# Precomputing the combined w_up weights in DRAM with paced copy and accumulate DMAs, and loading them in the up-projection pairs

A Trainium2 kernel in Tile, reviewed for correctness before it was run.

## The reference

~~~python
import jax, jax.numpy as jnp
from jax import lax
import numpy as np
D_MODEL = 1024
BATCH = 1
SEQ = 1024
DEPTH = 1
DEC_BATCH = 1
DEC_SEQ = 32
PAST_LEN = 512
CHUNK = 64
WINDOW = 128
WIN_CHUNKS = WINDOW // CHUNK
HEAD_DIM = 64
N_HEADS = D_MODEL // HEAD_DIM
N_KV_HEADS = 4
GROUP = N_HEADS // N_KV_HEADS
Q_DIM = N_HEADS * HEAD_DIM
KV_DIM = N_KV_HEADS * HEAD_DIM
CONV_DIM = D_MODEL
CONV_WIDTH = 3
N_MEM = 256
MEM_HEADS = 4
MEM_HEAD_DIM = 64
MEM_DIM = MEM_HEADS * MEM_HEAD_DIM
D_FF = 4 * D_MODEL
EPS = 1e-6
ATTN_SCALE = HEAD_DIM ** -0.5
MEM_SCALE = MEM_HEAD_DIM ** -0.5
IN_COLS = Q_DIM + 2 * KV_DIM + 3 * CONV_DIM + 2 * D_MODEL
SPLITS = (Q_DIM, Q_DIM + KV_DIM, Q_DIM + 2 * KV_DIM, Q_DIM + 2 * KV_DIM + CONV_DIM,
          Q_DIM + 2 * KV_DIM + 2 * CONV_DIM, Q_DIM + 2 * KV_DIM + 3 * CONV_DIM,
          Q_DIM + 2 * KV_DIM + 3 * CONV_DIM + D_MODEL)
kernel_name = 'hybrid_chunk_stream_swa_sink_shortconv_step'
def rms_norm(x, g):
    xf = x.astype(jnp.float32)
    y = xf * lax.rsqrt(jnp.mean(xf * xf, axis=-1, keepdims=True) + EPS)
    return (y * g.astype(jnp.float32)).astype(x.dtype)
def alibi_slopes():
    return jnp.exp2(-8.0 * jnp.arange(1, N_HEADS + 1, dtype=jnp.float32) / N_HEADS)
def sink_softmax(s, sink):
    m = jnp.maximum(jnp.max(s, axis=-1, keepdims=True), sink)
    p = jnp.exp(s - m)
    return p / (jnp.sum(p, axis=-1, keepdims=True) + jnp.exp(sink - m))
def window_attn_prompt(q, k, v, sink):
    B, S = q.shape[0], q.shape[1]
    nb = S // CHUNK
    J = (WIN_CHUNKS + 1) * CHUNK
    pad = ((0, 0), (WIN_CHUNKS * CHUNK, 0), (0, 0), (0, 0))
    kp = jnp.pad(k, pad).reshape(B, nb + WIN_CHUNKS, CHUNK, N_KV_HEADS, HEAD_DIM)
    vp = jnp.pad(v, pad).reshape(B, nb + WIN_CHUNKS, CHUNK, N_KV_HEADS, HEAD_DIM)
    kb = jnp.concatenate([kp[:, j:j + nb] for j in range(WIN_CHUNKS + 1)], axis=2)
    vb = jnp.concatenate([vp[:, j:j + nb] for j in range(WIN_CHUNKS + 1)], axis=2)
    qb = q.reshape(B, nb, CHUNK, N_KV_HEADS, GROUP, HEAD_DIM)
    s = jnp.einsum('bnqkgd,bnjkd->bnkgqj', qb, kb, preferred_element_type=jnp.float32) * ATTN_SCALE
    qpos = jnp.arange(S, dtype=jnp.int32).reshape(nb, CHUNK)
    kpos = (jnp.arange(nb, dtype=jnp.int32)[:, None] - WIN_CHUNKS) * CHUNK + jnp.arange(J, dtype=jnp.int32)[None, :]
    dist = jnp.abs(qpos[:, :, None] - kpos[:, None, :]).astype(jnp.float32)
    slopes = alibi_slopes().reshape(N_KV_HEADS, GROUP)
    bias = -slopes[None, None, :, :, None, None] * dist[None, :, None, None, :, :]
    valid = (kpos >= 0)[None, :, None, None, None, :]
    s = jnp.where(valid, s + bias, jnp.finfo(jnp.float32).min)
    sk = sink.astype(jnp.float32).reshape(N_KV_HEADS, GROUP)[None, None, :, :, None, None]
    p = sink_softmax(s, sk)
    o = jnp.einsum('bnkgqj,bnjkd->bnqkgd', p.astype(v.dtype), vb)
    return o.reshape(B, S, Q_DIM)
def window_attn_sample(q, k_new, v_new, k_cache, v_cache, sink):
    Bd, n = q.shape[0], q.shape[1]
    rows = k_cache.shape[1]
    kk = jnp.concatenate([k_cache, k_new], axis=1)
    vv = jnp.concatenate([v_cache, v_new], axis=1)
    qg = q.reshape(Bd, n, N_KV_HEADS, GROUP, HEAD_DIM)
    s = jnp.einsum('bqkgd,bjkd->bkgqj', qg, kk, preferred_element_type=jnp.float32) * ATTN_SCALE
    qpos = PAST_LEN + jnp.arange(n, dtype=jnp.int32)
    kpos = PAST_LEN - rows + jnp.arange(rows + n, dtype=jnp.int32)
    dist = jnp.abs(qpos[:, None] - kpos[None, :]).astype(jnp.float32)
    slopes = alibi_slopes().reshape(N_KV_HEADS, GROUP)
    s = s - slopes[None, :, :, None, None] * dist[None, None, None]
    sk = sink.astype(jnp.float32).reshape(N_KV_HEADS, GROUP)[None, :, :, None, None]
    p = sink_softmax(s, sk)
    o = jnp.einsum('bkgqj,bjkd->bqkgd', p.astype(vv.dtype), vv)
    return o.reshape(Bd, n, Q_DIM)
def memory_kv(mem, g_mem, w_ckv):
    kv = rms_norm(mem, g_mem) @ w_ckv
    mk, mv = jnp.split(kv, 2, axis=-1)
    B = mem.shape[0]
    return (mk.reshape(B, N_MEM, MEM_HEADS, MEM_HEAD_DIM), mv.reshape(B, N_MEM, MEM_HEADS, MEM_HEAD_DIM))
def trunk_layer(x, attn_core, conv_left, mem_k, mem_v, g_mix, w_in, conv_w, w_attn_out, w_conv_out,
                w_mix_out, g_cross, w_cq, w_co, g_mlp, w_up, w_down):
    B, n = x.shape[0], x.shape[1]
    h = rms_norm(x, g_mix)
    z = h @ w_in
    q, k, v, ch, cb, cc, ga, gb = jnp.split(z, SPLITS, axis=-1)
    q = q.reshape(B, n, N_HEADS, HEAD_DIM)
    k = k.reshape(B, n, N_KV_HEADS, HEAD_DIM)
    v = v.reshape(B, n, N_KV_HEADS, HEAD_DIM)
    a = attn_core(q, k, v) @ w_attn_out
    u = cc * ch
    up = jnp.concatenate([conv_left, u], axis=1)
    conv = up[:, 0:n] * conv_w[0]
    for j in range(1, CONV_WIDTH):
        conv = conv + up[:, j:j + n] * conv_w[j]
    bo = (cb * conv) @ w_conv_out
    x = x + (jax.nn.sigmoid(ga) * a + jax.nn.sigmoid(gb) * bo) @ w_mix_out
    hc = rms_norm(x, g_cross)
    cq = (hc @ w_cq).reshape(B, n, MEM_HEADS, MEM_HEAD_DIM)
    s = jnp.einsum('bqhd,bmhd->bhqm', cq, mem_k, preferred_element_type=jnp.float32) * MEM_SCALE
    p = jax.nn.softmax(s, axis=-1)
    co = jnp.einsum('bhqm,bmhd->bqhd', p.astype(mem_v.dtype), mem_v).reshape(B, n, MEM_DIM)
    x = x + co @ w_co
    hm = rms_norm(x, g_mlp)
    x = x + jnp.square(jax.nn.relu(hm @ w_up)) @ w_down
    return x, k, v, up[:, -(CONV_WIDTH - 1):]
def setup_inputs(seed: int = 0) -> dict:
    key = jax.random.key(seed)
    ks = jax.random.split(key, 24)
    f32 = jnp.float32
    win_rows = min(WINDOW, PAST_LEN)
    def nrm(k, shape, scale):
        return jax.random.normal(k, shape, f32) * scale
    def gain(k, shape):
        return 1.0 + 0.05 * jax.random.normal(k, shape, f32)
    return {
        'x_prompt': nrm(ks[0], (BATCH, SEQ, D_MODEL), 1.0),
        'x_sample': nrm(ks[1], (DEC_BATCH, DEC_SEQ, D_MODEL), 1.0),
        'mem_prompt': nrm(ks[2], (BATCH, N_MEM, D_MODEL), 1.0),
        'cache_attn_k': nrm(ks[3], (DEPTH, DEC_BATCH, win_rows, N_KV_HEADS, HEAD_DIM), 1.0),
        'cache_attn_v': nrm(ks[4], (DEPTH, DEC_BATCH, win_rows, N_KV_HEADS, HEAD_DIM), 1.0),
        'state_conv': nrm(ks[5], (DEPTH, DEC_BATCH, CONV_WIDTH - 1, CONV_DIM), 1.0),
        'cache_mem_k': nrm(ks[6], (DEPTH, DEC_BATCH, N_MEM, MEM_HEADS, MEM_HEAD_DIM), 1.0),
        'cache_mem_v': nrm(ks[7], (DEPTH, DEC_BATCH, N_MEM, MEM_HEADS, MEM_HEAD_DIM), 1.0),
        'norm_mix_g': gain(ks[8], (DEPTH, D_MODEL)),
        'w_in': nrm(ks[9], (DEPTH, D_MODEL, IN_COLS), D_MODEL ** -0.5),
        'conv_w': nrm(ks[10], (DEPTH, CONV_WIDTH, CONV_DIM), CONV_WIDTH ** -0.5),
        'attn_sink': nrm(ks[11], (DEPTH, N_HEADS), 0.5),
        'w_attn_out': nrm(ks[12], (DEPTH, Q_DIM, D_MODEL), Q_DIM ** -0.5),
        'w_conv_out': nrm(ks[13], (DEPTH, CONV_DIM, D_MODEL), CONV_DIM ** -0.5),
        'w_mix_out': nrm(ks[14], (DEPTH, D_MODEL, D_MODEL), D_MODEL ** -0.5),
        'norm_cross_g': gain(ks[15], (DEPTH, D_MODEL)),
        'norm_mem_g': gain(ks[16], (DEPTH, D_MODEL)),
        'w_cq': nrm(ks[17], (DEPTH, D_MODEL, MEM_DIM), D_MODEL ** -0.5),
        'w_ckv': nrm(ks[18], (DEPTH, D_MODEL, 2 * MEM_DIM), D_MODEL ** -0.5),
        'w_co': nrm(ks[19], (DEPTH, MEM_DIM, D_MODEL), MEM_DIM ** -0.5),
        'norm_mlp_g': gain(ks[20], (DEPTH, D_MODEL)),
        'w_up': nrm(ks[21], (DEPTH, D_MODEL, D_FF), D_MODEL ** -0.5),
        'w_down': nrm(ks[22], (DEPTH, D_FF, D_MODEL), 0.5 * D_FF ** -0.5),
        'norm_final_g': gain(ks[23], (D_MODEL,)),
    }
def reference(x_prompt, x_sample, mem_prompt, cache_attn_k, cache_attn_v, state_conv, cache_mem_k, cache_mem_v,
              norm_mix_g, w_in, conv_w, attn_sink, w_attn_out, w_conv_out, w_mix_out, norm_cross_g, norm_mem_g,
              w_cq, w_ckv, w_co, norm_mlp_g, w_up, w_down, norm_final_g):
    xp = x_prompt
    xs = x_sample
    prompt_rows = min(WINDOW, xp.shape[1])
    kp_l, vp_l, cp_l, mkp_l, mvp_l = [], [], [], [], []
    ks_l, vs_l, cs_l = [], [], []
    for l in range(DEPTH):
        sink = attn_sink[l]
        shared = (norm_mix_g[l], w_in[l], conv_w[l], w_attn_out[l], w_conv_out[l], w_mix_out[l],
                  norm_cross_g[l], w_cq[l], w_co[l], norm_mlp_g[l], w_up[l], w_down[l])
        mk, mv = memory_kv(mem_prompt, norm_mem_g[l], w_ckv[l])
        zero_left = jnp.zeros((xp.shape[0], CONV_WIDTH - 1, CONV_DIM), xp.dtype)
        xp, kp, vp, cpst = trunk_layer(xp, lambda q, k, v: window_attn_prompt(q, k, v, sink),
                                       zero_left, mk, mv, *shared)
        kp_l.append(kp[:, -prompt_rows:])
        vp_l.append(vp[:, -prompt_rows:])
        cp_l.append(cpst)
        mkp_l.append(mk)
        mvp_l.append(mv)
        kc, vc = cache_attn_k[l], cache_attn_v[l]
        xs, kn, vn, csst = trunk_layer(xs, lambda q, k, v: window_attn_sample(q, k, v, kc, vc, sink),
                                       state_conv[l], cache_mem_k[l], cache_mem_v[l], *shared)
        ks_l.append(kn)
        vs_l.append(vn)
        cs_l.append(csst)
    y_prompt = rms_norm(xp, norm_final_g)
    y_sample = rms_norm(xs, norm_final_g)
    return (y_prompt, y_sample,
            jnp.stack(kp_l), jnp.stack(vp_l), jnp.stack(cp_l), jnp.stack(mkp_l), jnp.stack(mvp_l),
            jnp.stack(ks_l), jnp.stack(vs_l), jnp.stack(cs_l))
_drawn_inputs = setup_inputs
def setup_inputs(seed=0):
    import zlib
    import numpy as np
    out = dict(_drawn_inputs(seed))
    spreads = {}
    factors = {'attn_sink': 6.201, 'norm_cross_g': 8.0}
    for name, (base, spread) in spreads.items():
        noise = np.random.default_rng([zlib.crc32(name.encode()), seed]).standard_normal(out[name].shape)
        drawn = base * np.exp(spread * noise) if base else spread * noise
        out[name] = __import__('jax').numpy.asarray(drawn.astype(out[name].dtype))
    for name, factor in factors.items():
        out[name] = (out[name] * factor).astype(out[name].dtype)
    return out
~~~

## The kernel before

This version passed the check below.

Parts that the change does not touch are left out, as marked.

~~~python
from contextlib import ExitStack
import numpy as np
import concourse.bass as bass
import concourse.tile as tile
from concourse import mybir
from concourse._compat import with_exitstack
from concourse.masks import make_identity
F32 = mybir.dt.float32
F32R = mybir.dt.float32r
AF = mybir.ActivationFunctionType
ALU = mybir.AluOpType
AX = mybir.AxisListType
PSUM = bass.MemoryType.PSUM
DRAM = bass.MemoryType.DRAM
P = 128
D = 1024
NT = 1056
NPR = 1024
CH = [(0, 384), (384, 384), (768, 288)]
NF = 8
KV = 4
EPS = 1e-6
NCT = 6
G_MIX, G_CROSS, G_MEM, G_MLP, G_FIN = 0, 8, 16, 24, 32
# ... lines 25 to 28 left out
NPARAM = 100
@with_exitstack
def hybrid_step(ctx: ExitStack, tc: tile.TileContext, io):
    nc = tc.nc
    act, dve, pool_e, pe, sp = nc.scalar, nc.vector, nc.gpsimd, nc.tensor, nc.sync
    uid = [0]
    def nm(s):
        uid[0] += 1
        return f"{s}_{uid[0]}"
    def opened(name, **kw):
        cm = tc.tile_pool(name=name, **kw)
# ... lines 40 to 42 left out
    misc = ctx.enter_context(tc.tile_pool(name="misc", bufs=1))
    wp = ctx.enter_context(tc.tile_pool(name="wp", bufs=3))
    tp = ctx.enter_context(tc.tile_pool(name="tp", bufs=1))
    ps_cm, ps = opened("ps", bufs=1, space=PSUM)
    dram = ctx.enter_context(tc.tile_pool(name="dram", bufs=1, space=DRAM))
    ga_pool = ctx.enter_context(tc.tile_pool(name="ga", bufs=3))
    prm = misc.tile([P, NPARAM], F32, name="prm")
    ident = misc.tile([P, P], F32, name="ident")
    ones = misc.tile([P, 1], F32, name="ones")
    ones_r = misc.tile([P, P], F32R, name="ones_r")
    nsink = misc.tile([P, 20], F32, name="nsink")
    def col(j):
        return prm[:, j : j + 1]
    def spill(name):
        return [dram.tile([P, NF, n], F32, name=f"{name}{c}") for c, (_, n) in enumerate(CH)]
    ao_d, bc_d, m1_d = spill("ao_d"), spill("bc_d"), spill("m1_d")
    xn_d = [dram.tile([P, NF, n], F32, name=f"xn_d{c}") for c, (_, n) in enumerate(CH[:2])]
    op_d = {k: dram.tile([P, 16, 384], F32, name=f"{k}_d") for k in ("b11", "b12", "b21", "b22", "n1", "n3", "t2", "n4")}
    hid2_d = dram.tile([P, 2, 16, 288], F32, name="hid2_d")
    wsum_d = [dram.tile([4, 2, P, 1024], F32, name=f"wsum_d{q}") for q in range(4)]
    sg_d = spill("sg_d")
    mk_d = dram.tile([2, P, 256], F32, name="mk_d")
    mv_d = dram.tile([2, P, 256], F32, name="mv_d")
    def pin(ins):
        return tc.keep_in_program_order(ins)
    def acc_tile(shape):
        return ps.tile(shape, F32, tag="acc", bufs=n_acc, name=nm("acc"))
    n_acc = 3
    def tmp(n, dt=F32):
        return tp.tile([P, n], dt, tag="ct", bufs=NCT, name=nm("ct"))
    def slot(pool, tag, n, dt=F32R, bufs=None):
        return pool.tile([P, n], dt, tag=tag, bufs=bufs, name=nm(tag))
    plan, worder, kept = [], [], {}
    def item(fn, *keys):
        plan.append((fn, keys))
        worder.extend(keys)
    LOOK = 2
    STOP = ("stop",)
    ready = []
    wpos = [0]
    def split(hi, lo, src):
        act.copy(hi, src)
        dve.tensor_sub(lo, src, hi.bitcast(F32))
    def weight(key):
        name, *at = key
        if name in ("w_down", "w_sum"):
            q, j, t = at
            return wsum_d[q][j, t] if name == "w_sum" else io[name][q, j, t]
        src = io[name]
        for j in at:
            src = src[j]
        return src
    fetched = []
    def fetch_w():
        raw = wp.tile([P, 1024], F32, tag="wr", bufs=2, name=nm("wr"))
        sp.dma_start(raw, weight(worder[wpos[0] + len(fetched)]))
        fetched.append(raw)
    def issue_w():
        if not fetched:
            fetch_w()
        raw = fetched.pop(0)
        key = worder[wpos[0]]
        hi = wp.tile([P, 1024], F32R, tag="wh", name=nm("wh"))
        lo = wp.tile([P, 1024], F32R, tag="wl", name=nm("wl"))
        if kept.get(key) is not None:
            sp.dma_start(lo.bitcast(F32), kept[key])
            act.copy(hi, raw)
        else:
            split(hi, lo, raw)
            if key in kept:
                kept[key] = dram.tile([P, 1024], F32, name=nm("wl_d"))
                sp.dma_start(kept[key], lo.bitcast(F32))
        ready.append((worder[wpos[0]], (hi, lo)))
        wpos[0] += 1
    def next_w(key):
        while len(ready) <= LOOK and wpos[0] < len(worder) and worder[wpos[0]] is not STOP:
            issue_w()
        k, w = ready.pop(0)
        assert k == key, (k, key)
        return w
    def run():
# ... lines 124 to 126 left out
    def gemm(out, w, acts):
        wh, wl = w
        for k, (hi, lo) in enumerate(acts):
            a = slice(k * P, k * P + P)
            pe.matmul(out, wh[:, a], hi, start=(k == 0), stop=False)
            pe.matmul(out, wh[:, a], lo, start=False, stop=False)
            pe.matmul(out, wl[:, a], hi, start=False, stop=(k == len(acts) - 1))
    def gemm_tok(a, ws, acts, cols):
        for k in range(NF):
            wh, wl = ws[k // 4]
            s = slice((k % 4) * 256, (k % 4) * 256 + 256)
            hi, lo = acts[k]
            pe.matmul(a, hi[:, cols], wh[:, s], start=(k == 0), stop=False)
            pe.matmul(a, lo[:, cols], wh[:, s], start=False, stop=False)
            pe.matmul(a, hi[:, cols], wl[:, s], start=False, stop=(k == NF - 1))
    BLOCKS = [[0, 128, 256], [0, 128, 256], [0, 128, 160]]
    R, RC = [None] * 3, [None] * 3
    accs = [None] * 3
    xacc = [None]
    def xacc_tile():
        xacc[0] = tp.tile([P, 1056], F32, tag="xacc", name=nm("xacc"))
        return xacc[0]
    def stats_col(accs, blocks, rcol):
        nb = len(blocks)
        pq = ps.tile([P, nb], F32, tag="pt", bufs=2, name=nm("pq"))
        for j, b in enumerate(blocks):
            for i, acc in enumerate(accs):
                pe.matmul(pq[:, j : j + 1], acc[:, b : b + P], ones, start=(i == 0), stop=(i == len(accs) - 1))
        v, s, y, t = (misc.tile([P, nb], F32, tag=x, bufs=2, name=nm(x)) for x in ("st_v", "st_s", "st_y", "st_t"))
        dve.tensor_scalar(v, pq, 1.0 / D, EPS, op0=ALU.mult, op1=ALU.add)
        act.activation(s, v, AF.Sqrt)
        dve.reciprocal(y, s)
        dve.tensor_mul(t, v, y)
        dve.tensor_mul(t, t, y)
        dve.tensor_scalar(t, t, -0.5, 1.5, op0=ALU.mult, op1=ALU.add)
        dve.tensor_mul(rcol, y, t)
    def stats_row(blocks, n, rcol):
        pr = ps.tile([P, n], F32, tag="pt", bufs=2, name=nm("pr"))
        dh, dl = tmp(n, F32R), tmp(n, F32R)
        for j, b in enumerate(blocks):
            s, r, eye = slice(j * P, b + P), rcol[:, j : j + 1], ident[:, j * P - b :]
            act.mul(dh[:, s], eye, r)
            dve.scalar_tensor_tensor(dl[:, s], eye, r, dh[:, s].bitcast(F32), op0=ALU.mult, op1=ALU.subtract)
# ... lines 170 to 172 left out
    def chunk_col(c):
        RC[c] = misc.tile([P, 3], F32, tag=f"rc{c}", name=nm("rc"))
        stats_col(accs[c], BLOCKS[c], RC[c])
    def chunk_row(c):
        n = CH[c][1]
        R[c] = misc.tile([P, n], F32, tag=f"R{c}", name=nm("R"))
        act.copy(R[c], stats_row(BLOCKS[c], n, RC[c]))
    def chunk_stats(c):
        chunk_col(c)
        chunk_row(c)
    def square_acc(x, f, c, on_pool=False):
# ... lines 184 to 188 left out
        if on_pool:
            pool_e.tensor_tensor(sq, x, x, op=ALU.mult)
        else:
            act.activation(sq, x, AF.Square)
        if f:
            pool_e.tensor_tensor(acc, acc, sq, op=ALU.add)
    def scaled_split(hi, lo, x, g):
        act.mul(hi, x, col(g))
        dve.scalar_tensor_tensor(lo, x, col(g), hi.bitcast(F32), op0=ALU.mult, op1=ALU.subtract)
    x_cm, xpool = opened("xpool", bufs=16)
    kv_cm, kvp = opened("kv", bufs=1)
    st_cm, st = opened("start", bufs=1, side="right")
    def raw_tile(dt=F32):
        return st.tile([P, NF * 384], dt, tag="raw", bufs=3, name=nm("raw"))
    xg = [[None] * NF for _ in CH]
    def norm_x():
        pool_e.memset(ones, 1.0)
        warm = misc.tile([P, 1], F32, name="warm")
        act.activation(warm, ones, AF.Sqrt)
        act.copy(ones_r, ones.to_broadcast([P, P]))
        make_identity(nc, ident)
        raws = []
        halves = [slice(0, 512), slice(512, 1024)]
        def load_w():
            raw = wp.tile([P, 1024], F32, tag="wr", bufs=2, name=nm("wr"))
            act.dma_start(prm, io["params"])
            fetched.append(raw)
            return [lambda h=h: sp.dma_start(raw[:, h], weight(worder[0])[:, h]) for h in halves]
        def load_x(first):
            for c, (o, n) in enumerate(CH):
                raw = raw_tile()[:, : NF * n].rearrange("p (f t) -> p f t", f=NF)
                for h in range(4):
                    sp.dma_start(raw[:, 2 * h : 2 * h + 2], io[f"x{c}"][:, 2 * h : 2 * h + 2])
                    if first:
                        first.pop(0)()
                    if (c, h) in ((0, 3), (1, 1)):
                        fetch_w()
                raws.append(raw)
        def first_w():
            raw, hi, lo = fetched.pop(0), *(wp.tile([P, 1024], F32R, tag=t, name=nm(t)) for t in ("wh", "wl"))
# ... lines 229 to 231 left out
        def parts(c, fs):
            for f in fs:
                xg[c][f] = (slot(xpool, f"X{c}", CH[c][1]), slot(xpool, f"X{c}", CH[c][1]))
                scaled_split(*xg[c][f], raws[c][:, f], G_MIX + f)
        def column(c):
            a, b = accs[c]
# ... lines 238 to 240 left out
        def squares(c):
            n = CH[c][1]
            sums = []
            for e, h in ((dve, 0), (pool_e, 4)):
                acc = st.tile([P, n], F32, tag=f"sum{h}", bufs=2 - h // 4, name=nm("sum"))
                for f in range(h, h + 4):
                    sq = acc if f == h else tmp(n)
                    act.activation(sq, raws[c][:, f], AF.Square)
                    if f > h:
                        e.tensor_tensor(acc, acc, sq, op=ALU.add)
                sums.append(acc)
            accs[c] = sums
        turn = ps.tile([P, P], F32, tag="pt", bufs=2, name=nm("pt"))
# ... lines 254 to 294 left out
    mrc = st.tile([P, 2], F32, name="mrc")
    mr = st.tile([P, 256], F32, name="mr")
    macc = st.tile([P, 256], F32, name="macc")
# ... lines 298 to 333 left out
    A = {}
    def open_att():
        closed(st_cm)
        A["cm"], A["pool"] = opened("att", bufs=1, reuse_waits="tile", side="right")
        C["pool"], C["bufs"] = A["pool"], 1
        for i in range(2):
# ... lines 340 to 346 left out
        C["cvt"] = A["pool"].tile([P, 4, 4], F32, name="cvt")
        do_KS(0)
        do_KS_rest(0)
    def at_tile(shape, dt, tag, bufs=1):
        pool = kvp if tag in ("kt", "VS", "QA", "QB", "QC") else A["pool"]
        return pool.tile(shape, dt, tag=tag, bufs=bufs, name=nm(tag))
# ... lines 353 to 432 left out
    class Unit:
        def __init__(self, kv, p):
            self.kv, self.p, self.sample = kv, p, p == 8
        def scores(self):
# ... lines 437 to 452 left out
            sc = ps.tile([P, G, 256], F32, tag="s", name=nm("sc"))
# ... lines 454 to 478 left out
        def turn(self):
            self.parts = []
            nkt = self.nk // P
            for t in range(nkt):
                pt = ps.tile([P, self.G * P], F32, tag="pt", bufs=2, name=nm("pt"))
# ... lines 484 to 490 left out
        def values(self):
            w = 32 if self.sample else P
            o = ps.tile([P, 4, w], F32, tag="o", name=nm("o"))
# ... lines 494 to 505 left out
    def conv_emit(which, f):
        if which == "C":
            cst["t2", f] = []
        if which == "H":
            u = cst["u", f] = C["pool"].tile([P, 1060], F32, tag="u", bufs=C["bufs"], name=nm("u"))
            pool_e.memset(u[:, 0:2], 0.0)
            pool_e.tensor_copy(u[:, 1026:1028], prm[:, STATE0 + 2 * f : STATE0 + 2 * f + 2])
        def emit(c, a):
# ... lines 514 to 523 left out
            elif which == "H":
                u, t = cst["u", f], dict(cst["t2", f])[c]
                dve.tensor_mul(u[:, 2 + o : 2 + o + npr], a[:, :npr], t[:, :npr])
                if n > npr:
                    dve.tensor_mul(u[:, 1028:1060], a[:, npr:], t[:, npr:])
                    cvt = C["cvt"]
                    pool_e.tensor_copy(cvt[:, f % 4, 0:2], u[:, 1024:1026])
                    pool_e.tensor_copy(cvt[:, f % 4, 2:4], u[:, 1058:1060])
                    g = {1: 2, 3: 2, 7: 4}.get(f)
                    if g:
                        sp.dma_start(io["o_conv"][:, f + 1 - g : f + 1], cvt[:, f % 4 + 1 - g : f % 4 + 1])
            else:
                b = cst["b", f, c]
# ... lines 537 to 539 left out
    def conv_taps(f, c):
# ... lines 541 to 546 left out
        for j in (1, 2):
            dve.scalar_tensor_tensor(s, u[:, o + j : o + j + m], col(CONV0 + 8 * j + f), s, op0=ALU.mult, op1=ALU.add)
        b = cst["b", f, c] = tmp(n)
        pool_e.tensor_tensor(b[:, :npr], s[:, :npr], R[c][:, :npr], op=ALU.mult)
        if n > npr:
            pool_e.tensor_tensor(b[:, npr:], s[:, npr + 2 :], R[c][:, npr:], op=ALU.mult)
    G = {}
    def gate_slot(c, f):
# ... lines 555 to 605 left out
    def sum_parts(j, t):
        s = [io["w_down"][q, j, t] for q in range(4)]
        d = [wsum_d[q][j, t] for q in range(4)]
        copies = [lambda to=to, x=x: pin(sp.dma_start(to, x)) for to, x in ((d[3], s[3]), (d[2], s[0]), (d[0], s[0]), (d[1], s[1]))]
        def add(to, x):
            return lambda: pin(pool_e.dma_start(to, x, accum_op=ALU.add, max_dma_last_dim=4096))
        return copies, [[add(d[3], s[2]), add(d[2], s[2])], [add(d[0], d[3]), add(d[1], d[3])], [add(d[1], s[0])]]
    sums = [sum_parts(j, t) for j in range(4) for t in range(2)]
    copies = [x for c, _ in sums for x in c]
    adds = [x for s in range(len(sums) + 2) for ph in (2, 1, 0) if 0 <= s - ph < len(sums) for x in sums[s - ph][1][ph]]
    for kv, starts in enumerate([(0, 1, 2, 4, 5, 6, 8, 9, 10)] * 3 + [(0, 1, 2, 3, 4, 5, 6, 7, 8)]):
        base = (0, 12, 23, 34)[kv]
        units = [Unit(kv, p) for p in range(9)]
        for unit, k in zip(units, starts):
            at(base + k + 3, unit.values)
        for unit, k in zip(units, starts):
            at(base + k, unit.scores)
        for unit, k in zip(units, starts):
            at(base + k + 2, unit.turn)
        if kv < 3:
# ... lines 626 to 636 left out
    for i, h in enumerate(h for stage in hosts for h in stage):
        extras = [(c, e) for c in range(2) for e in events.get(3 * i + c + 1, [])]
        pre = events.get(3 * i, [])
        if h[0] == "Q":
            fn, key = do_Q(h[1], h[2], extras), qt(h[1], h[2])
        elif h[0] == "K":
            fn, key = do_K(h[1], extras), ("w_in", 8 + h[1])
        else:
            fn, key = do_in(h, extras), ("w_in", in_col(h))
        item(lambda w, fn=fn, pre=pre: ([e() for e in pre], fn(w)), key)
    assert max(events) < 48
    S = {}
    def open_s():
        closed(A["cm"])
        S["pw_cm"], S["pw"] = opened("pw", bufs=1, reuse_waits="tile")
        S["cv_cm"], C["pool"] = opened("cv", bufs=1, reuse_waits="tile", side="right")
        C["bufs"] = 2
        C["cvt"] = C["pool"].tile([P, 4, 4], F32, name="cvt")
        S["xk_cm"], S["xk"] = opened("xk", bufs=1, reuse_waits="tile", side="right")
        PW["pool"] = S["pw"]
        lt()
        PW["pool"].tile([P, 384], F32, tag="s1", bufs=2, name=nm("s1"))
        for tag in ("wl2", "wh2"):
            PW["pool"].tile([P, 1024], F32R, tag=tag, name=nm(tag))
    PW = {}
    def lt(n=384):
        return PW["pool"].tile([P, n], F32, tag="lt", bufs=PW.get("lt", 4), name=nm("lt"))
    xk = {}
    xr = {}
    def x_raw(k):
        if k == 0:
            two = [at_tile([P, NT], F32R, t, 2).bitcast(F32) for t in ("KSh", "KSl")]
        elif k == 1:
            two = [C["pool"].tile([P, 1060], F32, tag="u", name=nm("u")), at_tile([P, 4, 256], F32, "bias").rearrange("p h k -> p (h k)")]
        else:
            two = [S["xk"].tile([P, 768], F32, tag="xk", bufs=4, name=nm("xk")) for _ in range(2)]
        xr[k] = b12, b22, b11, b21 = [t[:, a : a + 384] for t in two for a in (0, 384)]
        for t, c, f in ((b12, 1, k), (b22, 1, k + 4), (b11, 0, k), (b21, 0, k + 4)):
            sp.dma_start(t, io[f"x{c}"][:, f])
    def x_sums(k):
        b12, b22, b11, b21 = xr.pop(k)
        g, g4 = col(G_MIX + k), col(G_MIX + k + 4)
        act.mul(b12, b12, g)
# ... lines 680 to 687 left out
    def x_split(k, *kinds):
        for kind in kinds:
            x = xr.pop((kind, k))
            if kind == "N4":
                hi, lo = slot(xpool, "X1", 384), slot(xpool, "X1", 384)
            else:
                hi, lo = (S["tk"].tile([P, 384], F32R, tag="tk", bufs=24, name=nm("tk")) for _ in range(2))
            xk[kind, k] = hi, lo
            act.copy(hi, x)
            if kind in ("T2", "N1"):
                dve.tensor_sub(lo, x, hi.bitcast(F32))
            else:
                pool_e.tensor_tensor(lo, x, hi.bitcast(F32), op=ALU.subtract)
    raws, wset = {}, {}
    def pair_fetch(key, src1, src2):
        r1 = wp.tile([P, 1024], F32, tag="wr", bufs=2, name=nm("wr"))
        r2 = PW["pool"].tile([P, 1024], F32, tag="wr2", bufs=2, name=nm("wr2"))
        sp.dma_start(r1, src1)
        sp.dma_start(r2, src2)
        raws[key] = [r1, r2]
    def pair_issue(key, which):
        if which == 4 and len(raws[key]) == 2:
            pair_sums(key)
        src = {1: 0, 2: 1, 3: 2, 4: 3}[which]
        if which == 2:
            hi, lo = (PW["pool"].tile([P, 1024], F32R, tag=t, name=nm(t)) for t in ("wh2", "wl2"))
        else:
            hi, lo = (wp.tile([P, 1024], F32R, tag=t, name=nm(t)) for t in ("wh", "wl"))
        split(hi, lo, raws[key][src])
        wset[key, which] = (hi, lo)
    def pair_sums(key):
        r1, r2 = raws[key]
        a, b = slice(0, 512), slice(512, 1024)
        s31 = PW["pool"].tile([P, 1024], F32, tag="s31", name=nm("s31"))
        s24 = PW["pool"].tile([P, 1024], F32, tag="s24", name=nm("s24"))
        side = dve if key[0] == "x" else pool_e
        side.tensor_tensor(s31[:, b], r2[:, a], r2[:, b], op=ALU.add)
        pool_e.tensor_tensor(s24[:, a], r1[:, a], s31[:, b], op=ALU.add)
        pool_e.tensor_tensor(s24[:, b], r1[:, b], s24[:, a], op=ALU.add)
        side.tensor_tensor(s31[:, a], r1[:, a], r2[:, a], op=ALU.add)
        raws[key] += [s31, s24]
    def product(acc, w, half, acts, start):
        wh, wl = w
        for k, (hi, lo) in enumerate(acts):
            a = slice(512 * half + k * P, 512 * half + k * P + P)
            pe.matmul(acc, wh[:, a], hi, start=(start and k == 0), stop=False, skip_group_check=True)
            pe.matmul(acc, wh[:, a], lo, start=False, stop=False, skip_group_check=True)
            pe.matmul(acc, wl[:, a], hi, start=False, stop=(k == 3), skip_group_check=True)
    def resume():
        if worder[wpos[0]] is STOP:
            wpos[0] += 1
        issue_w()
    XP = [(("b", 4), ("b", 5))]
    XP += [((w, f), (w, f + 1)) for f in (2, 4, 6) for w in "CHB"]
    XP += [(("b", 6), ("b", 7))] + [(("a", f), ("a", f + 1)) for f in (0, 2, 4, 6)]
    LATE = 3
    xs1, xemit = {}, {}
    def x_fetch(i):
        if i < len(XP):
            pair_fetch(("x", i), *(io["w_in"][in_col(t)] for t in XP[i]))
    def x_issue(i, which):
        if i < len(XP):
            pair_issue(("x", i), which)
        elif which != 2:
            resume()
    def x_w(i, which):
        return wset[("x", i), which]
    x11, x21, x22 = (lambda k: xg[0][k]), (lambda k: xg[0][k + 4]), (lambda k: xg[1][k + 4])
    def x_put(i, half, c, v):
        tile = XP[i][half]
        if (i, half) not in xemit:
            xemit[i, half] = in_emit(tile)
        if tile[0] == "B":
            conv_taps(tile[1], c)
        xemit[i, half](c, v)
    def x_p1(i):
        A = acc_tile([P, 384])
        product(A, x_w(i, 1), 0, [x11(k) for k in range(4)], True)
        s1 = xs1[i] = PW["pool"].tile([P, 384], F32, tag="s1", bufs=2, name=nm("s1"))
        act.copy(s1, A)
        return A
    def x_p2(i, A):
        product(A, x_w(i, 1), 1, [x21(k) for k in range(4)], False)
        x_put(i, 0, 0, A)
    def x_c2(i, half):
        if i >= len(XP) - LATE:
            return
        a = ps.tile([P, CH[2][1]], F32, tag="pt", bufs=2, name=nm("pa"))
        gemm(a, x_w(i, 1 + half), xg[2])
        x_put(i, half, 2, a)
    def x_pair(i, after, early=0):
        t2, n1, n3, n4 = ([xk[kind, k] for k in range(4)] for kind in ("T2", "N1", "N3", "N4"))
        if not early:
            A = x_p1(i)
        after("B11")
        B, Cc = (acc_tile([P, 384]) for _ in range(2))
        product(B, x_w(i, 4), 0, t2, True)
        s1 = xs1.pop(i)
        u2 = lt()
        dve.tensor_sub(u2, B, s1)
# ... lines 788 to 795 left out
        if not early:
            x_c2(i, 0)
        after("W1")
        product(Cc, x_w(i, 4), 1, [x22(k) for k in range(4)], False)
        after("W4")
        dve.tensor_sub(u2, Cc, u2)
        x_put(i, 0, 1, u2)
        product(B, x_w(i, 2), 1, n4, False)
        after("W3")
        h21 = lt()
        dve.tensor_sub(h21, B, s1)
        x_put(i, 1, 0, h21)
        if early < 2:
            x_c2(i, 1)
        after("W2")
    def x_steps(i):
        if i == 0:
            todo = {"B11": lambda: x_issue(1, 4), "W4": lambda: x_issue(1, 3), "W2": lambda: [x_issue(1, 2), x_fetch(2), x_issue(2, 1)]}
        elif i == 1:
            todo = {"W4": lambda: x_issue(2, 4), "W3": lambda: x_issue(2, 3), "W2": lambda: x_issue(2, 2)}
        else:
            todo = {f"W{k}": lambda k=k: x_issue(i + 1, k) for k in (1, 4, 3, 2)}
            todo["B11"] = lambda: x_fetch(i + 1)
        def after(what):
            todo.get(what, lambda: None)()
            if what == "B11" and XP[i][0][0] == "a" and "cv_cm" in S:
                closed(S.pop("r2_cm"))
                closed(S.pop("cv_cm"))
                G["pool"] = ctx.enter_context(tc.tile_pool(name="gb", bufs=5, reuse_waits="tile", side="right"))
        return after
    def x_start():
        x_issue(0, 4)
        A = x_p1(0)
        x_issue(0, 3)
        x_c2(0, 0)
        x_p2(0, A)
        x_issue(1, 1)
        x_c2(0, 1)
        A = x_p1(1)
        x_p2(1, A)
        x_c2(1, 0)
    def s_begin():
        closed(kv_cm)
        S["tk_cm"], S["tk"] = opened("tk", bufs=1, reuse_waits="tile")
# ... lines 840 to 853 left out
    def open_r2():
        closed(S.pop("xk_cm"))
        S["r2_cm"], r2 = opened("r2", bufs=1, reuse_waits="tile", side="right")
        for c, (_, n) in enumerate(CH):
            R2.append(r2.tile([P, n], F32, tag=f"r2{c}", name=nm("r2")))
            act.activation(R2[c], R[c], AF.Square)
    for i in range(len(XP)):
        item(lambda i=i: x_pair(i, x_steps(i), {0: 2, 1: 1}.get(i, 0)))
        if i == 0:
            item(open_r2)
    Y = {}
# ... lines 865 to 873 left out
    def open_y(*_):
        closed(S["pw_cm"])
        closed(S["tk_cm"])
        Y["pool"] = ctx.enter_context(tc.tile_pool(name="ypool", bufs=16, reuse_waits="tile", side="right"))
    todo = []
    def loads(n):
        for dst, src, c, k in [todo.pop(0) for _ in range(min(n, len(todo)))]:
            load_split(dst, src, c, k)
    def do_attn_out(f, chunks, steps):
        def fn(w):
            for c in chunks:
                n = CH[c][1]
                a = acc_tile([P, n])
                gemm(a, w, aop[c])
                t = tmp(n)
                dve.tensor_mul(t, a, sg[c][f])
                sp.dma_start(m1_d[c][:, f], t)
                for at, e in steps:
                    if at == c:
                        e()
        return fn
    item(open_y)
    item(lambda: todo.extend((aop, ao_d, c, k) for c in range(3) for k in range(NF)))
    last = [t for pair in XP[len(XP) - LATE :] for t in pair]
    for t in last:
        item(do_in(t, [(2, lambda: loads(4))], (2,)), ("w_in", in_col(t)))
    for f in range(4):
        chunks = range(3) if f else (0, 1)
        item(do_attn_out(f, chunks, []), ("w_attn_out", f))
    for f in range(4, NF):
        item(do_attn_out(f, (0,), []), ("w_attn_out", f))
    item(lambda: todo.extend((bcp, bc_d, 0, k) for k in range(NF)))
    for f in (0, 4, 5, 6, 7):
        item(do_attn_out(f, (2,), [(2, lambda: loads(2))]), ("w_attn_out", f))
    item(lambda: todo.extend((bcp, bc_d, 2, k) for k in range(NF)))
    for f in range(4, NF):
        item(do_attn_out(f, (1,), [(1, lambda: loads(2))]), ("w_attn_out", f))
    run()
    todo.extend((bcp, bc_d, 1, k) for k in range(NF))
    closed(x_cm)
    xacc_tile()
    mpool = ctx.enter_context(tc.tile_pool(name="mpool", bufs=16, reuse_waits="tile"))
# ... lines 916 to 920 left out
    def mslot(n):
        return mpool.tile([P, 384], F32R, tag="M", name=nm("M"))[:, :n]
# ... lines 923 to 926 left out
    def do_conv_out(c, f):
        def fn(w):
# ... lines 929 to 931 left out
            t = cr.tile([P, n], F32, tag="sgl", bufs=3, name=nm("sgl"))
# ... lines 933 to 936 left out
            if c == 0:
                loads(1)
            (dve if f == NF - 1 else pool_e).tensor_tensor(t, t, t1, op=ALU.add)
            mg[c][f] = (mslot(n), mslot(n))
            split(*mg[c][f], t)
        return fn
    def do_mix(c, f):
        def fn(w):
            n = CH[c][1]
            xt = cr.tile([P, n], F32, tag="xt", bufs=3, name=nm("xt"))
            sp.dma_start(xt, io[f"x{c}"][:, f])
            a = acc_tile([P, n])
            gemm(a, w, mg[c])
# ... lines 950 to 955 left out
    def mem_key(src, tag, bufs=1):
        t = cr.tile([P, 256], F32, tag="mkr", bufs=1, name=nm("mkr"))
        for e in range(2):
            sp.dma_start(t[64 * e : 64 * e + 64], src)
        hi = cr.tile([P, 256], F32R, tag=f"{tag}h", bufs=bufs, name=nm("mkh"))
        lo = cr.tile([P, 256], F32R, tag=f"{tag}l", bufs=bufs, name=nm("mkl"))
        split(hi, lo, t)
        return hi, lo
    def mem_val(src, tag):
        t = cr.tile([P, 256], F32, tag="mkr", bufs=1, name=nm("mvr"))
        sp.dma_start(t, src)
        v = cr.tile([P, 4, 2, 64], F32R, tag=tag, name=nm("mv"))
        s3 = t.rearrange("p (h d) -> p h d", h=4)
        act.copy(v[:, :, 0], s3)
        dve.tensor_sub(v[:, :, 1], s3, v[:, :, 0].bitcast(F32))
        return v
# ... lines 972 to 975 left out
    def mem_load_s():
        svals.extend(mem_val(io["cmem_v"][j], f"sv{j}") for j in range(2))
    qc, co = {}, [[None, None] for _ in CH]
    def do_cq(c, j):
        def fn(w):
# ... lines 981 to 985 left out
            for e in range(2):
                own, other = slice(64 * e, 64 * e + 64), slice(64 - 64 * e, 128 - 64 * e)
                q = yslot(c)
                act.copy(q[own], t[own])
                dve.tensor_sub(q[other], t[own], q[own].bitcast(F32))
                qc[2 * j + e, c] = q
        return fn
    class Cross:
        def __init__(self, c, h):
            self.c, self.h, self.sample = c, h, h == 4
        def scores(self):
            c, h = self.c, self.h
            if self.sample:
                self.n, G = 32, 4
                keys = [mem_key(io["cmem_k"][i], "sk", 2) for i in range(4)]
                q = [qc[i, c][:, 160:288] for i in range(4)]
            else:
                self.n = min(CH[c][1], NPR - CH[c][0])
                G = self.n // P
# ... lines 1005 to 1007 left out
            sc = ps.tile([P, G, 256], F32, tag="s", name=nm("sc"))
# ... lines 1009 to 1011 left out
            stl = cr.tile([P, G, 256], F32, tag="S", bufs=2, name=nm("S"))
            nmx, den, rec = (cr.tile([P, G], F32, tag=t, bufs=2, name=nm(t)) for t in ("nmx", "den", "rec"))
# ... lines 1014 to 1020 left out
        def turn(self):
            self.parts = []
            G = self.G
            for t in range(2):
                pt = ps.tile([P, G, P], F32, tag="pt", bufs=2, name=nm("pt"))
# ... lines 1026 to 1028 left out
                ph = cr.tile([P, G, w], F32R, tag=f"PTh{t}", name=nm("PTh"))
                pl = cr.tile([P, G, w], F32R, tag=f"PTl{t}", name=nm("PTl"))
                split(ph, pl, pt[:, :, P - w :])
                self.parts.append((ph, pl))
        def values(self):
            c = self.c
# ... lines 1035 to 1037 left out
            o = ps.tile([P, P if self.sample else self.n], F32, tag="o", name=nm("o"))
            runs = [(h, slice(32 * h, 32 * h + 32)) for h in range(4)] if self.sample else [(self.h, slice(0, self.n))]
            for h, cols in runs:
                for t, (ph, pl) in enumerate(self.parts):
                    v = vals[t][:, h].rearrange("p a d -> p (a d)")
                    for i, p in enumerate((ph, pl)):
                        x = p[:, h] if self.sample else p.rearrange("p b t -> p (b t)")
                        pe.matmul(o[:, cols], v, x, start=(t == 0 and i == 0), stop=(t == 1 and i == 1))
            t = cr.tile([64, o.shape[-1]], F32, tag="tO", name=nm("tO"))
            act.copy(t, o[64:128])
            dve.tensor_add(t, o[0:64], t)
            for h, cols in runs:
                to = slice(256, 288) if self.sample else cols
                hi, lo = co[c][h // 2]
                rows = slice(64 * (h % 2), 64 * (h % 2) + 64)
                act.copy(hi[rows, to], t[:, cols])
                if h % 2 == 0:
                    dve.tensor_sub(lo[rows, to], t[:, cols], hi[rows, to].bitcast(F32))
                else:
                    h0 = cr.tile([64, cols.stop - cols.start], F32R, tag="h0", name=nm("h0"))
                    act.copy(h0, t[:, cols])
                    dve.tensor_sub(lo[rows, to], t[:, cols], h0.bitcast(F32))
    def do_co(c, half):
        def fn(w):
# ... lines 1062 to 1064 left out
            for f in fs:
                if f % 2 == 0:
                    two = [acc_tile([P, n]) for _ in range(2)]
                    for k, g in ((k, g) for k in range(2) for g in range(2)):
                        s = slice((((f + g) % 4) * 2 + k) * P, (((f + g) % 4) * 2 + k) * P + P)
                        hi, lo = co[c][k]
                        pe.matmul(two[g], wh[:, s], hi, start=(k == 0), stop=False)
                        pe.matmul(two[g], wh[:, s], lo, start=False, stop=False)
                        pe.matmul(two[g], wl[:, s], hi, start=False, stop=(k == 1))
                a = two[f % 2]
                x = x1[c][f]
                dve.tensor_add(x, a, x)
                if half == 0 and c == 2:
                    xm[c][f] = gain_split(x, G_MLP + f, c)
                square_acc(x, f, c)
            if half == 1 and c == 2:
                for f in fs:
                    xm[c][f] = gain_split(x1[c][f], G_MLP + f, c)
        return fn
    L = {}
# ... lines 1085 to 1105 left out
    def up_part(w, c, j):
        n = CH[c][1]
        a = ps.tile([P, n], F32, tag="pt", bufs=2, name=nm("pa")) if w[0] == "late" else acc_tile([P, n])
# ... lines 1109 to 1124 left out
    def comb_slot(kind, k):
        if kind in ("N1", "N3"):
            return mslot(384)
        return L["pool"].tile([P, 384], F32R, tag="hx", bufs=8, name=nm("hx")) if k < 2 else yslot(1)
# ... lines 1129 to 1144 left out
    UP = [(8 * g + i, 8 * g + i + 4) for g in range(1, 4) for i in range(4)]
# ... lines 1146 to 1161 left out
    def up_p1(i):
        A = acc_tile([P, 384])
        product(A, up_w(i, 1), 0, four(b11), True)
        s1 = s1s[i] = L["pool"].tile([P, 384], F32, tag="s1", bufs=2, name=nm("s1"))
# ... lines 1166 to 1175 left out
    def up_pair(i, after, early=0):
        ja, jb = UP[i]
        t2, n1, n3, n4 = ([comb[kind, k] for k in range(4)] for kind in ("T2", "N1", "N3", "N4"))
        if not early:
            A = up_p1(i)
        after("B11")
        B, C = (acc_tile([P, 384]) for _ in range(2))
# ... lines 1183 to 1228 left out
    H = {}
    dn, h2 = {}, [[None] * 16 for _ in range(2)]
    def open_down():
# ... lines 1232 to 1234 left out
        H["pool"] = ctx.enter_context(tc.tile_pool(name="hpool", bufs=16, reuse_waits="tile"))
        ps = ctx.enter_context(tc.tile_pool(name="ps2", bufs=1, space=PSUM, reuse_waits="tile"))
        n_acc = 6
    def hslot(n):
        return H["pool"].tile([P, n], F32R, tag=f"H{n}", name=nm("H"))
# ... lines 1240 to 1259 left out
    def refold(step):
        if step % 2 == 0:
# ... lines 1262 to 1264 left out
            if step < 8:
                for k in ("b12", "b22", "b11", "b21"):
                    fold[k] = H["pool"].tile([P, 384], F32, tag="fold", bufs=4, name=nm("fold"))
# ... lines 1268 to 1333 left out
    def up_start():
        up_issue(0, 4)
        A = up_p1(0)
# ... lines 1337 to 1339 left out
        A = up_p1(1)
# ... lines 1341 to 1343 left out
    def up_steps(i):
        def after(what):
            late = i - len(UP)
            if i == 0 or late == -2:
# ... lines 1348 to 1376 left out
    def up_last(i):
        A = up_p1(i)
# ... lines 1379 to 1381 left out
        A = up_p1(i + 1)
# ... lines 1383 to 1394 left out
    def squares_of(c, x):
# ... lines 1396 to 1401 left out
        done[c] += 1
    def to_x1(c, f, a, add=True, last=False):
        x = x1[c][f]
        (dve.tensor_add if add else dve.tensor_sub)(*((x, a, x) if add else (x, x, a)))
# ... lines 1406 to 1415 left out
    def prod(kind, j, t, then, begin=True, end=True):
# ... lines 1417 to 1423 left out
        return fn
    def two(half, j, t, f, begin, apart=False):
        def fn(w):
            first, last = t == 0 and (begin or apart), t == 1 and (apart or not begin)
# ... lines 1428 to 1439 left out
    def last_row(c, n):
# ... lines 1441 to 1443 left out
        for acc in accs[c]:
            pq = ps.tile([P, nb], F32, tag="pt", bufs=2, name=nm("pq"))
# ... lines 1446 to 1448 left out
        u, v, s, y, t, rc = (misc.tile([P, nb], F32, tag=x, bufs=2, name=nm(x)) for x in ("st_t", "st_v", "st_s", "st_y", "st_t", "st_v"))
# ... lines 1450 to 1456 left out
        pr = ps.tile([P, n], F32, tag="pt", bufs=2, name=nm("pr"))
# ... lines 1458 to 1467 left out
        r = misc.tile([P, n], F32, tag=f"R{c}", name=nm("R"))
        act.copy(r, again)
        return pr, r
    def final_last(c):
# ... lines 1472 to 1476 left out
        for k, shared, tag in ((2, False, "wh"), (2, True, "wl"), (2, True, "wh"), (1, False, "wr"), (1, False, "wr")):
            y = wp.tile([P, k, n], F32, tag=tag, bufs=2 if tag == "wr" else 3, name=nm("y"))
# ... lines 1479 to 1486 left out
    steps = [(j, t) for j in range(4) for t in range(2)]
    def want(*what):
        item(lambda: wanted.extend(x for w in what for x in w))
    def pace(left):
# ... lines 1491 to 1539 left out
_IN = {
# ... lines 1541 to 1547 left out
_OUT = {
# ... lines 1549 to 1575 left out
def kernel(**inputs):
# ... lines 1577 to 1614 left out
    for k, s in _IN.items():
# ... lines 1616 to 1618 left out
        io[k] = nc.dram_tensor(f"in_{k}", s, F32, kind="ExternalInput").ap()
    for k, s in _OUT.items():
        io[k] = nc.dram_tensor(f"out_{k}", s, F32, kind="ExternalOutput").ap()
# ... lines 1622 to 1638 left out
~~~

## The change

The up-projection pairs need four weight sums each, which GpSimd used to build in SBUF just before use. This version builds them ahead of time in DRAM: plain copies on the sync queue seed four buffers, and accumulating DMAs on the GpSimd queue add the remaining terms. The work is spread over the input-projection pairs, a few DMAs per pair, and any leftovers are flushed before the next phase. `pair_fetch` then loads the finished `s31` and `s24` tiles directly, and the input-projection sums keep their DVE and GpSimd split.

~~~diff
--- before.py
+++ after.py
@@ -58,8 +58,9 @@
     ao_d, bc_d, m1_d = spill("ao_d"), spill("bc_d"), spill("m1_d")
     xn_d = [dram.tile([P, NF, n], F32, name=f"xn_d{c}") for c, (_, n) in enumerate(CH[:2])]
     op_d = {k: dram.tile([P, 16, 384], F32, name=f"{k}_d") for k in ("b11", "b12", "b21", "b22", "n1", "n3", "t2", "n4")}
     hid2_d = dram.tile([P, 2, 16, 288], F32, name="hid2_d")
+    usum_d = [[dram.tile([12, P, 512], F32, name=f"us{k}{h}_d") for h in "ab"] for k in ("31", "24")]
     wsum_d = [dram.tile([4, 2, P, 1024], F32, name=f"wsum_d{q}") for q in range(4)]
     sg_d = spill("sg_d")
     mk_d = dram.tile([2, P, 256], F32, name="mk_d")
     mv_d = dram.tile([2, P, 256], F32, name="mv_d")
@@ -704,8 +705,14 @@
         r2 = PW["pool"].tile([P, 1024], F32, tag="wr2", bufs=2, name=nm("wr2"))
         sp.dma_start(r1, src1)
         sp.dma_start(r2, src2)
         raws[key] = [r1, r2]
+        if key[0] == "u":
+            for two, tag in zip(usum_d, ("s31", "s24")):
+                t = PW["pool"].tile([P, 1024], F32, tag=tag, name=nm(tag))
+                for h in range(2):
+                    sp.dma_start(t[:, 512 * h : 512 * h + 512], two[h][key[1]])
+                raws[key].append(t)
     def pair_issue(key, which):
         if which == 4 and len(raws[key]) == 2:
             pair_sums(key)
         src = {1: 0, 2: 1, 3: 2, 4: 3}[which]
@@ -719,13 +726,12 @@
         r1, r2 = raws[key]
         a, b = slice(0, 512), slice(512, 1024)
         s31 = PW["pool"].tile([P, 1024], F32, tag="s31", name=nm("s31"))
         s24 = PW["pool"].tile([P, 1024], F32, tag="s24", name=nm("s24"))
-        side = dve if key[0] == "x" else pool_e
-        side.tensor_tensor(s31[:, b], r2[:, a], r2[:, b], op=ALU.add)
+        dve.tensor_tensor(s31[:, b], r2[:, a], r2[:, b], op=ALU.add)
         pool_e.tensor_tensor(s24[:, a], r1[:, a], s31[:, b], op=ALU.add)
         pool_e.tensor_tensor(s24[:, b], r1[:, b], s24[:, a], op=ALU.add)
-        side.tensor_tensor(s31[:, a], r1[:, a], r2[:, a], op=ALU.add)
+        dve.tensor_tensor(s31[:, a], r1[:, a], r2[:, a], op=ALU.add)
         raws[key] += [s31, s24]
     def product(acc, w, half, acts, start):
         wh, wl = w
         for k, (hi, lo) in enumerate(acts):
@@ -740,8 +746,25 @@
     XP = [(("b", 4), ("b", 5))]
     XP += [((w, f), (w, f + 1)) for f in (2, 4, 6) for w in "CHB"]
     XP += [(("b", 6), ("b", 7))] + [(("a", f), ("a", f + 1)) for f in (0, 2, 4, 6)]
     LATE = 3
+    def up_sum_parts(at):
+        g, i = at // 4 + 1, at % 4
+        r1, r2 = (io["w_up"][8 * g + i + e : 8 * g + i + e + 2] for e in (0, 4))
+        a, b = slice(0, 512), slice(512, 1024)
+        r1a, r1b, r2a, r2b = r1[:, :, a], r1[:, :, b], r2[:, :, a], r2[:, :, b]
+        (s31a, s31b), (s24a, s24b) = [[t[at : at + 2] for t in two] for two in usum_d]
+        flat = lambda t: t.rearrange("i p c -> (i p) c")
+        def copy(to, x):
+            return lambda: pin(sp.dma_start(flat(to), flat(x)))
+        def add(to, x):
+            return lambda: pin(pool_e.dma_start(flat(to), flat(x), accum_op=ALU.add, max_dma_last_dim=2048))
+        return [copy(s31b, r2b), copy(s31a, r1a), copy(s24a, r1a), copy(s24b, r1b)], [
+            [add(s31b, r2a), add(s31a, r2a)], [add(s24a, s31b), add(s24b, s31b)], [add(s24b, r1a)]
+        ]
+    usums = [up_sum_parts(at) for at in range(0, 12, 2)]
+    ucopies = [x for c, _ in usums for x in c]
+    uadds = [x for s in range(len(usums) + 2) for ph in (2, 1, 0) if 0 <= s - ph < len(usums) for x in usums[s - ph][1][ph]]
     xs1, xemit = {}, {}
     def x_fetch(i):
         if i < len(XP):
             pair_fetch(("x", i), *(io["w_in"][in_col(t)] for t in XP[i]))
@@ -817,8 +840,14 @@
             todo = {f"W{k}": lambda k=k: x_issue(i + 1, k) for k in (1, 4, 3, 2)}
             todo["B11"] = lambda: x_fetch(i + 1)
         def after(what):
             todo.get(what, lambda: None)()
+            if i and what in ("W1", "W3"):
+                for x in ucopies[:1]:
+                    ucopies.pop(0)()
+            if i > 1 and what in ("B11", "W4", "W2"):
+                for x in uadds[:1]:
+                    uadds.pop(0)()
             if what == "B11" and XP[i][0][0] == "a" and "cv_cm" in S:
                 closed(S.pop("r2_cm"))
                 closed(S.pop("cv_cm"))
                 G["pool"] = ctx.enter_context(tc.tile_pool(name="gb", bufs=5, reuse_waits="tile", side="right"))
@@ -891,8 +920,9 @@
                 for at, e in steps:
                     if at == c:
                         e()
         return fn
+    item(lambda: [x() for x in ucopies + uadds])
     item(open_y)
     item(lambda: todo.extend((aop, ao_d, c, k) for c in range(3) for k in range(NF)))
     last = [t for pair in XP[len(XP) - LATE :] for t in pair]
     for t in last:
~~~

## The check

The check is the build for the chip, then a run in the instruction-level simulator with its race detector on. The run must end, and the outputs must be finite and agree with the reference within bounds. The ways it can end:

A. it passes
B. a data race: two accesses to the same memory (SBUF, PSUM or DRAM) that nothing orders, a PSUM bank conflict among them
C. a semaphore race: a wait that different increments can meet, or an increment or clear that is not ordered with a wait and can change what the wait sees
D. deadlock or hang: instructions wait on each other for ever, whether the build finds the cycle, the simulator stops, or the run times out
E. NaN or inf turns up in an output or on the way
F. wrong values: finite, but they differ from the reference by more than the check allows
G. a read of memory that was never written or still holds another tile's data, or an access out of bounds
H. the build refuses the kernel: no space, an operand or instruction that the hardware rules do not allow, or a check of the builder such as low-precision accumulation
I. the chip stops the program with an error

## The review, before the run

**Order of seed copies and accumulates (highest risk).** Every accumulate needs its destination seeded first. Tile derives RAW and WAW order from the order in which the code emits instructions, so emission order decides the result.

`ucopies` holds 6 × 4 = 24 entries and `uadds` holds 6 × 5 = 30. In `after`, `if i and what in ("W1", "W3")` emits two copies per pair from pair 1. `if i > 1 and what in ("B11", "W4", "W2")` emits three adds per pair from pair 2. `XP` has 1 + 9 + 1 + 4 = 15 pairs. The copies therefore finish in pair 12 (24 / 2) and the adds finish in pair 11 (30 / 3), so the adds overtake the copies.

Write Cn and An for entries of the two lists. The skewed order of `uadds` is:
- A0–1: item 0, phase 0.
- A2–3: item 0, phase 1. A4–5: item 1, phase 0.
- A6: item 0, phase 2. A7–8: item 1, phase 1. A9–10: item 2, phase 0.

Trace by pair, in the order B11, W1, W4, W3, W2:
- Pair 1: C0, C1.
- Pair 2: A0, C2, A1, C3, A2. Every seed is present.
- Pair 3: A3, C4, A4, C5, A5. Every seed is present, A4 and A5 by one step.
- Pair 4: A6, C6, A7, C7, A8. Every seed is present.
- Pair 5: A9, C8, A10, C9, A11. A9 is `add(s31b, r2a)` for item 2, but its seed `copy(s31b, r2b)` is C8, emitted one step later. A10 likewise precedes C9.
- Pair 6: A12 precedes C10, A13 precedes C11, and A14 precedes C12.
- The lag continues to item 5. A27–A29 come in pair 11, while C22 and C23 come in pair 12.

Tile will order C8 after A9 as a WAW pair, so nothing races. The copy erases the sum. For item 2 the final contents are `s31b = r2b`, `s31a = r1a`, `s24a = r1a` and `s24b = r1b + r1a`; every `r2` contribution to the last three is gone. Items 3 and 4 end the same way, and item 5 also loses A29. Items 0 and 1 are correct. Up pairs 4 to 11 of 12 therefore use wrong combined weights, an error of the order of the weights themselves.

**NaN on the way.** A9 accumulates onto rows 4:6 of an unwritten `us31b_d`, which the simulator may hold as NaN. Every such destination is later overwritten by its copy. A27 even reads an unseeded `s31b`, but C22 overwrites its target. No NaN remains in DRAM when `pair_fetch` loads the sums. Whether the simulator stops at the accumulate itself is the open point between E, G and F.

**Flush item.** `item(lambda: [x() for x in ucopies + uadds])` finds both lists empty and repairs nothing.

**Algebra and indices.** With all seeds in place, the three phases reproduce `pair_sums`. For `at` 0, 2, …, 10, rows `8 * g + i + e` match `UP[at]` and `UP[at + 1]`. `two[h][key[1]]` puts half a in columns 0:512 and half b in 512:1024. `pair_issue` reads indices 2 and 3 as before, and `len(raws[key]) == 2` skips `pair_sums`. Safe.

**DMA shapes.** `i p c -> (i p) c` merges cleanly on both sides: row stride 512 in the destination, 1024 in `w_up`. Each run is 2 KiB. Accumulate is issued from GpSimd, as the Trainium skill's DMA page requires. Safe.

**Slots.** `s31` and `s24` have one buffer each and are now first written at fetch. If pair 1 is fetched before pair 0's issues, its DMA waits for the splits of pair 0. Those splits do not depend on that DMA, so no cycle is visible, though the start of the up phase is not shown.

**x path.** `dve` replaces `side` with the same operands. Safe.

The least trusted place is the pacing in `x_steps.after`.

A 2%, B 2%, C 1%, D 5%, E 26%, F 43%, G 17%, H 3%, I 1%.

Forecast: F

## The result

The version produced NaN or inf.

~~~text
NonfiniteError: us31b_d_98 has 131072 nan elements, 100%
~~~

## The repair

A later version passed the same check. Against the failing version:

~~~diff
--- before.py
+++ after.py
@@ -835,22 +835,22 @@
         if i == 0:
             todo = {"B11": lambda: x_issue(1, 4), "W4": lambda: x_issue(1, 3), "W2": lambda: [x_issue(1, 2), x_fetch(2), x_issue(2, 1)]}
         elif i == 1:
             todo = {"W4": lambda: x_issue(2, 4), "W3": lambda: x_issue(2, 3), "W2": lambda: x_issue(2, 2)}
         else:
             todo = {f"W{k}": lambda k=k: x_issue(i + 1, k) for k in (1, 4, 3, 2)}
             todo["B11"] = lambda: x_fetch(i + 1)
         def after(what):
             todo.get(what, lambda: None)()
-            if i and what in ("W1", "W3"):
+            if i and what in ("W1", "W4", "W3"):
                 for x in ucopies[:1]:
                     ucopies.pop(0)()
-            if i > 1 and what in ("B11", "W4", "W2"):
+            if i > 1 and what in ("B11", "H", "W1", "W2"):
                 for x in uadds[:1]:
                     uadds.pop(0)()
             if what == "B11" and XP[i][0][0] == "a" and "cv_cm" in S:
                 closed(S.pop("r2_cm"))
                 closed(S.pop("cv_cm"))
                 G["pool"] = ctx.enter_context(tc.tile_pool(name="gb", bufs=5, reuse_waits="tile", side="right"))
         return after
     def x_start():
         x_issue(0, 4)
~~~

## Why

The fault is the pacing in `after` inside `x_steps`. `if i and what in ("W1", "W3")` emits two seed copies per pair from pair 1. `if i > 1 and what in ("B11", "W4", "W2")` emits three accumulates per pair from pair 2. The lists hold 24 copies and 30 adds, but each add needs its own seed first. Nothing ties an add to its copy except the counts.

Number the copies C0–C23 and the adds A0–A29 in list order. Each pair calls `after` in the shown order B11, W1, W4, W3, W2.

- Pair 1: C0, C1.
- Pair 2: A0, C2, A1, C3, A2.
- Pair 3: A3, C4, A4, C5, A5.
- Pair 4: A6, C6, A7, C7, A8.
- Pair 5: A9 comes at B11, before C8 at W1.

Every add up to A8 finds its seed. A9 is `add(s31b, r2a)` for the third item (`at` = 4), which writes rows 4:6 of the tile named `us31b_d`. Its seed is `copy(s31b, r2b)`, which is C8.

An accumulate reads its destination. Rows 4:6 had never been written, so the simulator held NaN there and the sum is NaN. A slice of two rows is 2 × 128 × 512 = 131072 elements, the number in the message, at 100%; rows 10:12, which A27 reads as its source before their seed C20, are such a slice. The whole tile would be 12 × 128 × 512 = 786432, so the message speaks of one access. A14, A19 and A24 also come before their seeds.

C8 is ordered after A9 and overwrites its sum. Had the run gone to its end, items 2 to 5 would have ended finite but wrong, as the review traced (not run).

The line of the repair that cures this is the copy line, now `("W1", "W4", "W3")`. Three copies per pair from pair 1 put C0 to C[3p−4] in place before B11 of pair p. At three adds per pair, the add at B11 of pair p is A[3p−6], W1 emits C[3p−3] and then A[3p−5], and W2 emits A[3p−4]. An add Ak never needs a seed later than Ck, so every seed comes first. The copies end in pair 8 and the adds in pair 11. This is a true cure: the emission order is now right and the sums are whole. It still rests on counts, not on a stated dependency.

The add line cannot cure the fault alone. With copies left at two per pair, A9 would still come at or before B11 of pair 5, ahead of C8. The copy line alone, with the old add points, also satisfies the count (not run).

The added `"H"` is not settled. No `after("H")` appears in the shown lines of `x_pair`; a call could only lie in the omitted stretch before `after("W1")`. If it fired in every pair there, the rate would be four adds per pair. A25, `add(s31a, r2a)` of the last item, would then come in pair 8 before C21 at W1, which is the same fault. The later version passed, which speaks against such a call in every pair.

The message does not say which add noticed the value, or whether on a read or on a write.

## On a chip

Yes: on a chip the early accumulates would add onto whatever DRAM held, and the late seed copies would then erase them, leaving finite but wrong combined weights for up pairs 4 to 11 with no error. This rests on the emission order in the code and on the Trainium skill's DMA page, which says an accumulate reads its destination and writes it later; no chip run is shown.

## The review in hindsight

The review found the cause and named where the adds first overtake the copies: "Pair 5: A9, C8, A10, C9, A11", with A9 emitted before its seed and rows 4:6 of `us31b_d` unwritten. It chose F where the run gave E.

What went wrong is the forecast drawn from two sentences that hold by the trace: "Every such destination is later overwritten by its copy", leading to "No NaN remains in DRAM when `pair_fetch` loads the sums." That judges the end state of DRAM, while the question was which failure comes first. It ranked F first, as if a passing NaN would go unnoticed, and left that as "the open point between E, G and F".

Its own trace showed the rest. A9 is the first add emitted before its seed. Its destination is a fresh DRAM tile whose rows 4:6 have no writer before it, and `accum_op=ALU.add` reads that destination. Never-written memory is NaN in the simulator, A27 reads an unseeded `s31b` as its source, and E covers a NaN on the way. The wrong values would have reached the outputs only through the up projection, long after.

The counts (24 and 30, pairs 12 and 11), the list order and the final contents given for item 2 all hold.

## What to carry to other kernels

When two lists of DMAs are drained at different paces, write out the merged order and check each consumer against its producer. A lead in the first few trips proves little: here two copies against three adds per pair lost its lead only in pair 5. An accumulating DMA reads its destination, so a seed emitted late is first an unwritten read and then an overwrite. To forecast how a run fails, take the earliest event that a check refuses and not the final contents.
